# A change to a kernel

A Trainium2 kernel in Tile for eight cores. Each change is traced through the code before it is run; then its result is given, and at the end why.

## The inputs

From the reference program:

~~~python
D_MODEL = 1024
BATCH = 1
SEQ = 256
DEPTH = 1
CHUNK = 64
Q_BLOCK = 128
FOX_HEAD_DIM = 128
N_FOX_HEADS = D_MODEL // FOX_HEAD_DIM
FOX_WIDTH = N_FOX_HEADS * FOX_HEAD_DIM
SGU_GROUP_DIM = 128
N_SGU_GROUPS = D_MODEL // SGU_GROUP_DIM
SGU_WIDTH = N_SGU_GROUPS * SGU_GROUP_DIM
SGU_LEN = 128
D_FF = 4 * D_MODEL
RMS_EPS = 1e-6
LN_EPS = 1e-5
COL_Q = 0
COL_K = COL_Q + FOX_WIDTH
COL_V = COL_K + FOX_WIDTH
COL_F = COL_V + FOX_WIDTH
COL_U = COL_F + N_FOX_HEADS
COL_SV = COL_U + SGU_WIDTH
COL_GA = COL_SV + SGU_WIDTH
COL_GB = COL_GA + D_MODEL
IN_WIDTH = COL_GB + D_MODEL
kernel_name = "fox_gmlp_gated_macaron_block"
_drawn_inputs = setup_float32
def setup_float32(seed: int = 0) -> dict:
    key = jax.random.key(0)
    ks = jax.random.split(key, 24)
    L, D, F = DEPTH, D_MODEL, D_FF
    nrm = lambda k, shape, fan_in: jax.random.normal(k, shape, jnp.float32) * (fan_in ** -0.5)
    gain = lambda k, shape: 1.0 + 0.05 * jax.random.normal(k, shape, jnp.float32)
    return {
        "x": jax.random.normal(ks[0], (BATCH, SEQ, D), jnp.float32),
        "ffn1_pre_g": gain(ks[1], (L, D)),
        "ffn1_w_gate": nrm(ks[2], (L, D, F), D),
        "ffn1_w_up": nrm(ks[3], (L, D, F), D),
        "ffn1_w_down": nrm(ks[4], (L, F, D), F),
        "ffn1_post_g": gain(ks[5], (L, D)),
        "mix_pre_g": gain(ks[6], (L, D)),
        "w_in": nrm(ks[7], (L, D, IN_WIDTH), D),
        "b_forget": jax.random.uniform(ks[8], (L, N_FOX_HEADS), jnp.float32, 2.0, 6.0),
        "sgu_ln_g": gain(ks[9], (L, SGU_WIDTH)),
        "sgu_ln_b": 0.02 * jax.random.normal(ks[10], (L, SGU_WIDTH), jnp.float32),
        "sgu_w_s": nrm(ks[11], (L, N_SGU_GROUPS, SGU_LEN, SGU_LEN), SGU_LEN),
        "sgu_b_s": 1.0 + 0.02 * jax.random.normal(ks[12], (L, N_SGU_GROUPS, SGU_LEN), jnp.float32),
        "w_out": nrm(ks[13], (L, D, D), D),
        "mix_post_g": gain(ks[14], (L, D)),
        "ffn2_pre_g": gain(ks[15], (L, D)),
        "ffn2_w_gate": nrm(ks[16], (L, D, F), D),
        "ffn2_w_up": nrm(ks[17], (L, D, F), D),
        "ffn2_w_down": nrm(ks[18], (L, F, D), F),
        "ffn2_post_g": gain(ks[19], (L, D)),
    }
def setup_float32(seed=0):
    import zlib
    import numpy as np
    out = dict(_drawn_inputs(seed))
    spreads = {}
    factors = {'sgu_ln_g': 2.715, 'sgu_ln_b': 6.899, 'sgu_b_s': 5.957, 'ffn2_post_g': 3.609}
    for name, (base, spread) in spreads.items():
        noise = np.random.default_rng([zlib.crc32(name.encode()), seed]).standard_normal(out[name].shape)
        drawn = base * np.exp(spread * noise) if base else spread * noise
        out[name] = __import__('jax').numpy.asarray(drawn.astype(out[name].dtype))
    for name, factor in factors.items():
        out[name] = (out[name] * factor).astype(out[name].dtype)
    return out
def setup_inputs():
    return {k: jnp.asarray(v).astype(jnp.bfloat16) for k, v in setup_float32(0).items()}
~~~

## The kernel

This version passes the check below. Parts that the changes do not touch are left out, as marked.

~~~python
from concourse import mybir
import concourse.bass as bass
AF = mybir.ActivationFunctionType
OP = mybir.AluOpType
AX = mybir.AxisListType
ET = mybir.EngineType
BF = mybir.dt.bfloat16
F32 = mybir.dt.float32
ALL = ("core_a", "core_b", "hbm")
G8 = [list(range(8))]
Q0, K0, V0, F0, U0, SV0, GA0, GB0 = 0, 1024, 2048, 3072, 3080, 4104, 5128, 6152
NEG = -1.0e30
EPS_HI, EPS_LO = 9.98377799987793e-07, 1.622538547962904e-09
SHIFT = 17.0
E_SHIFT = 24154952.7535753
HALVES = [(0, 128), (128, 128)]
def input_shard_spec():
    return {
        "ffn1_w_gate": (None, None, ALL),
        "ffn1_w_up": (None, None, ALL),
        "ffn1_w_down": (None, ALL, None),
        "ffn2_w_gate": (None, None, ALL),
# ... lines 23 to 31 left out
LAT = {"PE": 0.3, "ACT": 0.2, "DVE": 0.14, "POOL": 0.14, "X": 0.0, "SP": 0.65, "DMA": 0.35}
SELF = {"PE": 0.0, "ACT": 0.15, "DVE": 0.13, "POOL": 0.1, "SP": 0.0, "DMA": 0.0}
BIAS = 1
T0 = 4.3
SLOW = 0.2
FILL = 0.6
NEAR = 0.04
NORM = (False, False)
PEN = 0.1
MIXP = 0.0
TUNE = """
# ... lines 43 to 65 left out
    def __init__(self, engs, fn, deps, lat, bank, prio, name):
        self.engs, self.fn = engs, fn
        self.deps = [e for d in deps if d is not None for e in (d if isinstance(d, list) else [d])]
        self.lat_, self.bank, self.prio, self.name = lat, bank, prio, name
        self.start = None
        self.eng, self.dur = engs[0]
        self.level = 0.0
    @property
    def lat(self):
        return LAT[self.eng] if self.lat_ is None else self.lat_
    def end_for(self, eng):
        if self.eng == eng and eng != "X" and self.lat_ is None:
            return self.start + self.dur + SELF[eng]
        return self.start + self.dur + self.lat
class Bank:
    def __init__(self):
        self.turn = (None, 0.0)
        self.readers = []
        self.idx = None
class Plan:
    def __init__(self, nbanks):
        self.ops = []
        self.nbanks = nbanks
        self.base = 0.0
    def add(self, eng, dur, fn, deps=(), lat=None, bank=None, prio=0.0, name="", reads=(), writes=()):
        engs = [(eng, dur)] if isinstance(eng, str) else list(zip(eng, dur))
        op = Op(engs, fn, deps, lat, bank, prio + self.base, name)
        op.flex = not isinstance(eng, str)
        op.touch = list(reads) + list(writes) + ([bank] if bank is not None else [])
        for b in reads:
            b.readers.append(op)
        self.ops.append(op)
        return op
# ... lines 99 to 178 left out
def DBG(seq):
    pass
def kernel(tc, ins, outs):
    nc = tc.nc
    out = outs[0]
    with tc.sbuf_pool(name="w", bufs=1) as wp, tc.psum_pool(name="ps", bufs=1) as pp:
        cnt = [0]
        def sb(name, shape, dt=BF):
            cnt[0] += 1
            return wp.tile(shape, dt, name=f"{name}_{cnt[0]}")
        banks = [pp.tile([128, 512], F32, name=f"bank{i}") for i in range(8)]
        pid = nc.sync.partition_id()
        x = ins["x"]
        xin = [sb(f"x{h}", [128, 1024]) for h in range(2)]
        nc.sync.dma_start(out=xin[0][:], in_=x[0, 0:128, :])
        GN = ["ffn1_pre_g", "ffn1_post_g", "mix_pre_g", "mix_post_g", "ffn2_pre_g", "ffn2_post_g"]
        g8 = sb("g8", [8, 128])
        nc.scalar.dma_start(out=g8[:], in_=ins[GN[0]][0].rearrange("(c f) -> c f", f=128))
        def alloc_ffn(n):
            return sb(f"wg{n}", [128, 8, 512]), sb(f"wu{n}", [128, 8, 512]), sb(f"wd{n}", [128, 4, 1024])
        xr = sb("xr", [32, 1024])
        def load_xr():
            for off, n in HALVES:
                nc.sync.dma_start(out=xr[off // 8 : (off + n) // 8, :], in_=x[0, bass.ds(pid * (n // 8) + off, n // 8), :])
        def load_ffn(n, big, w):
            wg, wu, wd = w
            for dst, src, k in (
                (wg, ins[f"ffn{n}_w_gate"][0].rearrange("(c p) n -> p c n", p=128), 1),
                (wu, ins[f"ffn{n}_w_up"][0].rearrange("(c p) n -> p c n", p=128), 1),
                (wd, ins[f"ffn{n}_w_down"][0].rearrange("(c p) n -> p c n", p=128), 0),
            ):
                if k:
                    m = 2 if big else 1
                    for i in range(0, 8, m):
                        nc.sync.dma_start(out=dst[:, i : i + m, :], in_=src[:, i : i + m, :])
                        if dst is wg and i == 0:
                            nc.sync.dma_start(out=xin[1][:], in_=x[0, 128:256, :])
                    if big and dst is wg:
                        load_xr()
                else:
                    for i in range(4):
                        nc.sync.dma_start(out=dst[:, i, :], in_=src[:, i, :])
        def late_ffn2():
            gu = []
            for dst, src in ((w2[0], ins["ffn2_w_gate"]), (w2[1], ins["ffn2_w_up"])):
                v = src[0].rearrange("(c p) n -> p c n", p=128)
                gu += [(dst[:, i, :], v[:, i, :]) for i in range(8)]
            v = ins["ffn2_w_down"][0].rearrange("(c p) n -> p c n", p=128)
            return gu, [(w2[2][:, i, o : o + 512], v[:, i, o : o + 512]) for i in range(4) for o in (0, 512)]
        w1 = alloc_ffn(1)
        load_ffn(1, True, w1)
        wi = ins["w_in"][0].rearrange("(c p) n -> p c n", p=128)
        wvsf = sb("wvsf", [128, 8, 257])
        wz = {}
        def load_in(dst, col):
            for i, w in ((0, 2), (2, 2), (4, 2), (6, 2)):
                nc.sync.dma_start(out=dst[:, i : i + w, :], in_=wi[:, i : i + w, bass.ds(pid * 128 + col, 128)])
        with nc.allow_non_contiguous_dma(reason="forget column"):
            nc.sync.dma_start(out=wvsf[:, :, 256:257], in_=wi[:, :, bass.ds(pid + F0, 1)])
        load_in(wvsf[:, :, 0:128], V0)
        load_in(wvsf[:, :, 128:256], SV0)
        COLS = {"q": Q0, "k": K0, "u": U0, "ga": GA0, "gb": GB0}
        for nme in ("q", "k", "u", "ga", "gb"):
            wz[nme] = sb("w" + nme, [128, 8, 128])
        wo = sb("wo", [128, 1024])
        def late_in(nme):
            if nme == "o":
                return [(wo[:, o : o + 512], ins["w_out"][0, :, o : o + 512]) for o in (0, 512)]
            return [(wz[nme][:, i : i + 2, :], wi[:, i : i + 2, bass.ds(pid * 128 + COLS[nme], 128)]) for i in (0, 2, 4, 6)]
        w2 = alloc_ffn(2)
        neghalf = sb("neghalf", [128, 128], F32)
        nc.vector.memset(neghalf[:], -0.5)
        ident = sb("ident", [128, 128])
        nc.vector.memset(ident[:], 0.0)
        nc.gpsimd.affine_select(out=ident[:], in_=ident[:], compare_op=OP.not_equal, fill=1.0, base=0,
                                pattern=[[-1, 128]], channel_multiplier=1)
        identf = sb("identf", [128, 128], F32)
        nc.vector.tensor_copy(identf[:], ident[:])
        warm = sb("warm", [1, 1], F32)
        nc.scalar.activation(out=warm[:], in_=neghalf[0:1, 0:1], func=AF.Erf)
        onesm = sb("onesm", [128, 128])
        nc.vector.memset(onesm[:], 1.0 / 1024)
        neg2 = sb("neg2", [128, 1], F32)
        nc.vector.memset(neg2[:], -2.0)
        ones = sb("ones", [128, 128])
        nc.vector.memset(ones[:], 1.0)
        onesf = sb("onesf", [128, 128], F32)
        nc.vector.memset(onesf[:], 1.0)
        onesnf = sb("onesnf", [128, 128], F32)
        nc.vector.memset(onesnf[:], -1.0)
        cneg = sb("cneg", [128, 1], F32)
        nc.vector.memset(cneg[:], 2.1859234 - SHIFT)
        cbias = sb("cbias", [128, 1], F32)
        nc.vector.memset(cbias[:], -1.5566530323676593)
        Utb = sb("Utb", [128, 128])
        nc.gpsimd.affine_select(out=Utb[:], in_=ones[:], compare_op=OP.is_ge, fill=0.0, base=0,
                                pattern=[[1, 128]], channel_multiplier=-1)
        Rc = sb("Rc", [128, 128])
        nc.vector.tensor_scalar(Rc[:], Utb[:], 1.0, None, op0=OP.subtract)
        mask = sb("mask", [128, 128])
        nc.vector.memset(mask[:], 0.0)
        nc.gpsimd.affine_select(out=mask[:], in_=mask[:], compare_op=OP.is_ge, fill=NEG, base=0,
                                pattern=[[-1, 128]], channel_multiplier=1)
        blk = sb("blk", [128, 128], F32)
        nc.vector.memset(blk[:], 1.0 / 1024)
        nc.gpsimd.affine_select(out=blk[:], in_=blk[:], compare_op=OP.is_ge, fill=0.0, base=0,
                                pattern=[[-8, 16], [0, 8]], channel_multiplier=1)
        nc.gpsimd.affine_select(out=blk[:], in_=blk[:], compare_op=OP.is_ge, fill=0.0, base=7,
                                pattern=[[8, 16], [0, 8]], channel_multiplier=-1)
        sel = sb("sel", [40, 128])
        nc.vector.tensor_copy(sel[32:40, :].rearrange("p (t c) -> p t c", c=8), ident[32:40, 32:40].unsqueeze(1).to_broadcast([8, 16, 8]))
        g40 = sb("g40", [40, 128])
        for i in range(1, 6):
            nc.gpsimd.dma_start(out=g40[i * 8 - 8 : i * 8, :], in_=ins[GN[i]][0].rearrange("(c f) -> c f", f=128))
        ws = sb("ws", [128, 128])
        nc.gpsimd.dma_start(out=ws[:], in_=ins["sgu_w_s"][0, 0])
        lnb = sb("lnb", [128, 128])
        nc.gpsimd.dma_start(out=lnb[:], in_=ins["sgu_ln_b"][0:1, :].to_broadcast([128, 128]))
        lng_bf = sb("lngb", [128, 1])
        bs = sb("bs", [1, 128])
        bfg_bf = sb("bfgb", [128, 1])
        with nc.allow_non_contiguous_dma(reason="small"):
            nc.gpsimd.dma_start(out=lng_bf[:], in_=ins["sgu_ln_g"][0].rearrange("(p o) -> p o", o=1))
            nc.gpsimd.dma_start(out=bs[:], in_=ins["sgu_b_s"][0])
            nc.gpsimd.dma_start(out=bfg_bf[:], in_=ins["b_forget"][:, :].to_broadcast([128, 1]))
        rv, ag, agr, shared = {}, {}, {}, []
        for h in range(2):
            for st_ in range(3):
                if (st_, h) != (2, 1):
                    shp = [128, 8, 128] if st_ == 2 else [128, 2, 8, 64]
                    rv[st_, h] = sb(f"rv{st_}{h}", shp)
                    ag[st_, h] = sb(f"ag{st_}{h}", shp)
                    shared += [rv[st_, h][:], ag[st_, h][:]]
        for q in range(2):
            rv[2, 1, q] = sb(f"rvt{q}", [128, 8, 64])
            ag[2, 1, q] = sb(f"agt{q}", [64, 8, 128])
            shared += [rv[2, 1, q][:], ag[2, 1, q][:]]
        nsem = 24
        for st_ in range(2):
            for h in range(1 if NORM[st_] else 2):
                agr[st_, h] = sb(f"agr{st_}{h}", [128, 8, 16], F32)
                shared.append(agr[st_, h][:])
                nsem += h
        P = Plan(7)
        mm = nc.tensor.matmul
        def pe_t(cols):
            return max(0.03, cols / 1945.0)
        def dve_t(cols):
            return 0.068 + cols / 960.0
        def act_t(cols):
            return 0.07 + cols / 1150.0
        def pool_t(cols):
            return 0.06 + cols / 360.0
        def at(t, name=""):
            return P.add("X", t, None, name=name)
        with tc.collective(replica_groups=G8, shared_outs=shared, sems=nsem) as cc:
            sem_i = [0]
            def bcast(dst, src, kb, deps, pr, slow=0.0, **kw):
                sem = cc.sems[sem_i[0]]
                sem_i[0] += 1
                def fn():
                    cc.remote_dma_broadcast_einops(dst, src, remote_sem=sem, **kw)
                    cc.wait_inc(sem, 16, acquire=[dst])
                return P.add("DMA", kb / 44.0, None, [P.add("POOL", 0.04, fn, deps, lat=0.36 + slow, prio=pr, name="bcast")], prio=pr, name="dma")
            def pow1(dst, src, deps, pr):
                return P.add("POOL", 0.5, lambda: nc.gpsimd.tensor_tensor(
                    out=dst, in0=src, in1=neghalf[0 : src.shape[0], 0:1], op=OP.pow), deps, prio=pr, name="pow")
            I32 = mybir.dt.int32
            def chain(eng, items, deps, pr, reads=()):
                o = None
                for d, f in items:
                    o = P.add(eng, d, f, (list(deps) if o is None else [o]), prio=pr, reads=reads)
                return o
            def rsqrt(shape, v, deps, pr, reads=()):
                ve = nc.vector
                y, yc, h, u, r = (sb(k, shape, F32) for k in ("y", "yc", "h", "u", "r"))
                D = 0.085
                o1 = P.add("DVE", D, lambda: ve.tensor_scalar(y[:].bitcast(I32), v().bitcast(I32), -0.5, 1597463007.0, op0=OP.mult, op1=OP.add),
                           deps, prio=pr, reads=reads)
                o2 = P.add("DVE", D, lambda: ve.tensor_tensor(out=u[:], in0=y[:], in1=y[:], op=OP.mult), [o1], prio=pr)
                o3 = P.add("DVE", D, lambda: ve.tensor_tensor(out=h[:], in0=u[:], in1=v(), op=OP.mult), [o2], prio=pr, reads=reads)
                o4 = P.add("DVE", D, lambda: ve.tensor_scalar(yc[:], y[:], 0.37552075, None, op0=OP.mult), [o1], prio=pr)
                o5 = P.add("DVE", D, lambda: ve.scalar_tensor_tensor(out=u[:], in0=h[:], scalar=-1.25213745 / 0.37552075, in1=h[:], op0=OP.add, op1=OP.mult),
                           [o3], prio=pr)
                o6 = P.add("DVE", D, lambda: ve.scalar_tensor_tensor(out=r[:], in0=u[:], scalar=1.8766169 / 0.37552075, in1=yc[:], op0=OP.add, op1=OP.mult),
                           [o4, o5], prio=pr)
                return r, o6
            epsr = sb("epsr", [2, 128])
            P.base = 30.0
            epsd_ = P.add("DVE", 0.2, lambda: (nc.vector.memset(epsr[:], EPS_LO), nc.vector.memset(epsr[0:1, :], EPS_HI)))
            tg0 = at(2.6)
            tgall = at(8.8)
            GT = sb("GT", [128, 48], F32)
            b = Bank()
            g0 = P.add("PE", 0.05, lambda b=b: mm(banks[b.idx][:, 0:8], lhsT=g8[:], rhs=ident[0:8, 0:8], start=True, stop=True),
                       [tg0], bank=b, prio=60)
            g0e = P.add("DVE", 0.1, lambda b=b: nc.vector.tensor_copy(GT[:, 0:8], banks[b.idx][:, 0:8]), [g0], reads=[b], prio=60)
            b = Bank()
            g1 = P.add("PE", 0.05, lambda b=b: mm(banks[b.idx][:, 0:40], lhsT=g40[:], rhs=ident[0:40, 0:40], start=True, stop=True),
                       [tgall], bank=b)
            GA = sb("GA", [128, 48], F32)
            g1e = P.add("DVE", 0.1, lambda b=b: nc.vector.tensor_copy(GA[:, 8:48], banks[b.idx][:, 0:40]), [g1], reads=[b])
            def halfg():
                nc.vector.tensor_scalar(GA[:, 8:16], GA[:, 8:16], 0.5, None, op0=OP.mult)
                nc.vector.tensor_scalar(GA[:, 40:48], GA[:, 40:48], 0.5, None, op0=OP.mult)
            g2e = P.add("DVE", 0.2, halfg, [g1e])
            gfin = sb("gfin", [128, 128], F32)
            b = Bank()
            g1 = P.add("PE", 0.1, lambda b=b: mm(banks[b.idx][:, 0:128], lhsT=sel[32:40, :], rhs=g40[32:40, :], start=True, stop=True), [tgall], bank=b, prio=-20)
            gfe = P.add("DVE", 0.2, lambda b=b: nc.vector.tensor_scalar(gfin[:], banks[b.idx][:, 0:128], 0.5, None, op0=OP.mult), [g1], reads=[b], prio=-20)
            def gain(i, t):
                return GA[:, i * 8 : i * 8 + 8].unsqueeze(1).to_broadcast([128, t, 8])
            P.base = 0.0
            xT = sb("xT", [128, 8, 256])
            rB1 = sb("rB1", [128, 256], F32)
            xTr, rBr = [], []
            for h in range(2):
                txq = [at(2.8 if h == 0 else 4.45)] * 2
                tx = txq[1]
                es = []
                for q in range(2):
                    b = Bank()
                    def f(b=b, h=h, q=q):
                        for c in range(4):
                            c8 = q * 4 + c
                            mm(banks[b.idx][:, c * 128 : c * 128 + 128], lhsT=xin[h][:, c8 * 128 : c8 * 128 + 128], rhs=ident[:],
                               start=True, stop=True)
                    o = P.add("PE", 0.43, f, [txq[q]], bank=b, prio=50)
                    def e(b=b, h=h, q=q):
                        nc.vector.tensor_tensor(out=xT[:, q * 4 : q * 4 + 4, h * 128 : h * 128 + 128],
                                                in0=banks[b.idx][:].rearrange("p (c t) -> p c t", c=4),
                                                in1=GT[:, q * 4 : q * 4 + 4].unsqueeze(2).to_broadcast([128, 4, 128]), op=OP.mult)
                    def e2(b=b, h=h, q=q):
                        for c in range(4):
                            c8 = q * 4 + c
                            nc.scalar.mul(xT[:, c8, h * 128 : h * 128 + 128], banks[b.idx][:, c * 128 : c * 128 + 128], GT[:, c8 : c8 + 1])
# ... lines 415 to 437 left out
            def f():
                nc.vector.tensor_copy(wsT[:], banks[bW.idx][:, 0:128])
                nc.vector.memset(wsT[64:128, 0:64], 0.0)
            c2 = P.add("DVE", 0.4, f, [c1], reads=[bW])
            bB = Bank()
            def f():
                o = banks[bB.idx][:, 0:128]
                mm(o, lhsT=lnb[:], rhs=wsT[:], start=True, stop=False)
                mm(o, lhsT=ones[0:1, :], rhs=bs[:], start=False, stop=True)
# ... lines 447 to 450 left out
            def f():
                nc.vector.tensor_scalar(Bc[:], banks[bB.idx][:, 0:128], 0.5, None, op0=OP.mult)
                nc.vector.tensor_scalar(lng[:], lng_bf[:], 0.5, None, op0=OP.mult)
                nc.vector.tensor_copy(bfg[:], bfg_bf[:])
# ... lines 455 to 458 left out
            def f():
                for c in range(8):
                    mm(banks[bX.idx][:, c * 32 : c * 32 + 32], lhsT=xr[:, c * 128 : c * 128 + 128], rhs=ident[0:32, 0:32], start=True, stop=True)
# ... lines 462 to 469 left out
            def f():
                nc.vector.tensor_reduce(out=ev0[:], in_=banks[bE.idx][:, 0:256].rearrange("p (t c) -> p t c", c=8), axis=AX.X, op=OP.add)
                nc.vector.tensor_scalar(ev0b[:], ev0[0:1, :], 1e-6, 1e-6, op0=OP.add, op1=OP.mult)
# ... lines 473 to 476 left out
            pr = lambda i: -BIAS * i
            def down_rs(dst, mms, groups, deps, p_, n=128, slow=0.0, split=True):
                tt = n // 8
                np_ = 2 if split else 1
# ... lines 481 to 488 left out
                        def f(bk=bks[bb], bb=bb, kts=kts, gi_=gi_, fin_=fin_, dls=range(dd)):
                            for dl in dls:
                                for k in kts:
                                    mms(banks[bk.idx][:, dl * n : dl * n + n], bb * dd + dl, k,
                                        gi_ == 0 and k == kts[0] and dl == 0, fin_ and k == kts[-1])
# ... lines 494 to 499 left out
                        def e(bk=bks[bb], bb=bb, hd=hd):
                            src = banks[bk.idx][:, 0:256].rearrange("p (d s t) -> p s t d", d=dd, t=tt)
                            d0 = bb * dd % cw
                            dst_ = part[:, bb * dd // cw, :, :, d0 : d0 + dd]
                            if hd["o"].eng == "ACT":
                                nc.scalar.copy(out=dst_, in_=src)
                            else:
                                nc.vector.tensor_copy(dst_, src)
# ... lines 508 to 510 left out
                for k in range(np_):
                    rs.append(bcast(dst[:, k] if split else dst[:], part[:, k].rearrange("p s t c -> p (s t c)"), n / 4 / np_,
                                    evs[k * len(evs) // np_ : (k + 1) * len(evs) // np_], p_ - 0.1 * k, slow, rearrange="R p (S e) -> S p R e"))
                return rs if split else rs[0]
            def ffn(h, chunk, cdeps, rB, rdep, w, wt, dst, stream, slow=0.0):
                wg, wu, wd = w
                n = 128
                p_ = pr(h)
                b0, b1 = Bank(), Bank()
                loc = (lambda m, ft: ((b0, b1)[m], ft * n)) if stream else (lambda m, ft: ((b0, b1)[ft // 2], (2 * m + ft % 2) * n))
                go, upo = [], []
                for m_, (lst, ww, wti) in enumerate(((go, wg, wt[0]), (upo, wu, wt[1]))):
                    for j in range(4):
                        bk = loc(m_, 0 if stream else j)[0]
                        halves = ((0, 8),) if stream else ((0, 4), (4, 8))
                        def f(ww=ww, j=j, m_=m_, ch=(0, 8)):
                            cs, fts = ((2 * j, 2 * j + 1), range(4)) if stream else (range(*ch), (j,))
                            for c in cs:
                                for ft in fts:
                                    b_, o_ = loc(m_, ft)
                                    mm(banks[b_.idx][:, o_ : o_ + n], lhsT=ww[:, c, ft * 128 : ft * 128 + 128], rhs=chunk(c),
                                       start=c == 0 and o_ == 0, stop=c == 7, skip_group_check=True)
                        prev = lst[-1:] + (go[-1:] if m_ and not stream else [])
                        for ch in halves:
                            cd = [cdeps[j // 2 if stream else ch[0] // 4]]
                            o = P.add("PE", (ch[1] - ch[0]) * pe_t(n), lambda f=f, ch=ch: f(ch=ch), cd + [wti[j] if stream else wti[3]] + prev, bank=bk, prio=p_, name="gu")
                            prev = [o]
                        lst.append(o)
                hh = sb("hh", [128, 4, n])
                gs = []
                for k in range(2):
                    gr = sb("gr", [128, 2, n])
                    sg = sb("sg", [128, 2, n])
                    sl = sb("sl", [128, 2, n])
                    gd = go[3] if stream else go[2 * k + 1]
                    ud = upo[3] if stream else upo[2 * k + 1]
                    gps = lambda k=k: banks[loc(0, 2 * k)[0].idx][:, loc(0, 2 * k)[1] : loc(0, 2 * k)[1] + 2 * n].rearrange("p (a t) -> p a t", a=2)
                    if rB is None:
                        b_ = P.add("ACT", act_t(2 * n), lambda gps=gps, sg=sg: nc.scalar.activation(out=sg[:], in_=gps(), func=AF.Sigmoid), [gd], reads=[loc(0, 2 * k)[0]], prio=p_)
                        c_ = P.add("DVE", dve_t(2 * n), lambda gps=gps, sg=sg, sl=sl: nc.vector.tensor_tensor(out=sl[:], in0=gps(), in1=sg[:], op=OP.mult),
                                   [b_], reads=[loc(0, 2 * k)[0]], prio=p_)
                    else:
                        a = P.add("DVE", dve_t(2 * n), lambda gps=gps, gr=gr: nc.vector.tensor_tensor(
                            out=gr[:], in0=gps(), in1=rB.unsqueeze(1).to_broadcast([128, 2, n]), op=OP.mult), [gd, rdep], reads=[loc(0, 2 * k)[0]], prio=p_)
                        b_ = P.add("ACT", act_t(2 * n), lambda gr=gr, sg=sg: nc.scalar.activation(out=sg[:], in_=gr[:], func=AF.Sigmoid), [a], prio=p_)
                        c_ = P.add("DVE", dve_t(n), lambda gr=gr, sg=sg, sl=sl: nc.vector.tensor_tensor(out=sl[:], in0=gr[:], in1=sg[:], op=OP.mult), [b_], prio=p_)
                    gs.append(P.add("DVE", dve_t(2 * n), lambda k=k, sl=sl: nc.vector.tensor_tensor(
                        out=hh[:, 2 * k : 2 * k + 2, :], in0=banks[loc(1, 2 * k)[0].idx][:, loc(1, 2 * k)[1] : loc(1, 2 * k)[1] + 2 * n].rearrange("p (a t) -> p a t", a=2),
                        in1=sl[:], op=OP.mult), [c_, ud], reads=[loc(1, 2 * k)[0]], prio=p_))
                groups = [((0, 1, 2), wt[2][2]), ((3,), wt[2][3])] if stream and h == 0 else [((0, 1, 2, 3), wt[2][3])]
                rs = []
                for q, d_ in enumerate(dst):
                    nq = n // len(dst)
                    def mms(o, d, ft, start, stop, q=q, nq=nq):
                        mm(o, lhsT=wd[:, ft, d * 128 : d * 128 + 128],
                           rhs=hh[:, ft, :] if nq == n else hh[:, ft, :].rearrange("p (s t) -> p s t", s=8)[:, :, q * nq // 8 : (q + 1) * nq // 8],
                           start=start, stop=stop, skip_group_check=True)
                    rs.append(down_rs(d_, mms, groups, gs, p_ - 1.0 * q, nq, slow, stream))
                return rs
            def ew(name, engs, cols, op, out_, a_, b_, deps, p_, reads=()):
                h = {}
                def f():
                    e = nc.vector if h["o"].eng == "DVE" else nc.gpsimd
                    e.tensor_tensor(out=out_(), in0=a_(), in1=b_(), op=op)
                h["o"] = P.add(engs, tuple(dve_t(cols) if e == "DVE" else pool_t(cols) for e in engs), f, deps, prio=p_, reads=reads, name=name)
                return h["o"]
            def bc(r_, t):
                return r_.unsqueeze(2).to_broadcast([128, t, 8])
            DP = ("DVE", "POOL")
            def post(rvt, n, dep, p_, gi, res, resdep, ev, evdep, gnext, xout, norm):
                t = n // 8
                bk, bm = Bank(), Bank()
                o = None
                for k in range(2):
                    def f(k=k):
                        o_ = banks[bk.idx][:, 0:n].rearrange("p (t c) -> p t c", c=8)[:, :, 4 * k : 4 * k + 4]
                        for r in range(8):
                            mm(o_, lhsT=ident[:], rhs=rvt[:, k, r, :].rearrange("p (t c) -> p t c", c=4), start=r == 0 and k == 0, stop=r == 7,
                               skip_group_check=True)
                    o = P.add("PE", 8 * pe_t(n // 2), f, [dep[k], o], bank=bk, prio=p_, name="sum")
                sq = sb("sq", [128, n])
                a = P.add("ACT", act_t(n), lambda: nc.scalar.activation(out=sq[:], in_=banks[bk.idx][:, 0:n], func=AF.Square), [o], prio=p_, reads=[bk])
                sqv = sq[:].rearrange("p (t c) -> p t c", c=8)
                def f():
                    o_ = banks[bm.idx][:, 0:t]
                    mm(o_, lhsT=ones[0 : 2 if ev is None else 1, :], rhs=epsr[:, 0:t] if ev is None else ev, start=True, stop=False)
                    for c in range(8):
                        mm(o_, lhsT=onesm[:], rhs=sqv[:, :, c], start=False, stop=c == 7)
                m = P.add("PE", 0.36, f, [a, evdep, epsd], bank=bm, prio=p_)
                yg = sb("yg", [128, t, 8], F32)
                g = P.add("DVE", dve_t(n), lambda: nc.vector.tensor_tensor(
                    out=yg[:], in0=banks[bk.idx][:, 0:n].rearrange("p (t c) -> p t c", c=8), in1=gain(gi, t), op=OP.mult),
                    [o, g2e], reads=[bk], prio=p_)
                r_, d = rsqrt([128, t], lambda: banks[bm.idx][:, 0:t], [m], p_, [bm])
                xg = sb("xg", [128, 2, t, 4])
                xgv = xg[:].rearrange("p h t c -> p t h c")
                hc = lambda a: a.rearrange("p t (h c) -> p t h c", c=4)
                yn = sb("yn", [128, t, 8], F32)
                q = ew("yn", ("DVE",), n, OP.mult, lambda: yn[:], lambda: yg[:], lambda: bc(r_[:], t), [d, g], p_)
                q2 = ew("xn", ("DVE",), n, OP.add, lambda: xout, lambda: yn[:], lambda: res, [q, resdep], p_)
                evb, ed, r2, rd = pre_stats(xout, n, q2, p_, gnext == 4 and not norm)
                q1 = ew("xg", ("DVE",), n, OP.mult, lambda: xgv, lambda: hc(xout), lambda: GA[:, gnext * 8 : gnext * 8 + 8].rearrange("p (h c) -> p h c", c=4).unsqueeze(1).to_broadcast([128, t, 2, 4]), [q2, g2e], p_ + 0.5)
                return q2, xg, q1, r2, rd, evb, ed
            def final(rvt, n, dep, p_, ev, evdep, res, resdep, dst, ov):
                bk, bm = Bank(), Bank()
                def f():
                    for r in range(8):
                        mm(banks[bk.idx][0:n, 0:128], lhsT=rvt[:, r, :], rhs=ident[:], start=r == 0, stop=r == 7)
                o = P.add("PE", 8 * pe_t(128), f, [dep], bank=bk, prio=p_, name="sum")
                ss = sb("ss", [n, 1], F32)
                junk = sb("junk", [n, 128])
                a = P.add("ACT", 0.1 + act_t(128), lambda: nc.scalar.activation(out=junk[:], in_=banks[bk.idx][0:n, 0:128], func=AF.Square, accum_out=ss[:]),
                          [o], prio=p_, reads=[bk])
                def f():
                    o_ = banks[bm.idx][0:n, 0:1]
                    mm(o_, lhsT=ev, rhs=ones[0 : ev.shape[0], 0:1], start=True, stop=False)
                    mm(o_, lhsT=blk[0:n, 0:n], rhs=ss[:], start=False, stop=True)
                m = P.add("PE", 0.3, f, [a, evdep], bank=bm, prio=p_)
                yg = sb("yg", [n, 128], F32)
                g = P.add("DVE", dve_t(128), lambda: nc.vector.tensor_tensor(out=yg[:], in0=banks[bk.idx][0:n, 0:128], in1=gfin[0:n, :], op=OP.mult),
                          [o, gfe], reads=[bk], prio=p_)
                r_, d = rsqrt([n, 1], lambda: banks[bm.idx][0:n, 0:1], [m], p_, [bm])
                ob = sb("ob", [n, 128])
                o = P.add("DVE", dve_t(128), lambda: nc.vector.scalar_tensor_tensor(out=ob[:], in0=yg[:], scalar=r_[:], in1=res[:], op0=OP.mult, op1=OP.add),
                          [d, g, resdep], prio=p_)
                a4 = bcast(dst[:], ob[:], n / 4, [o], p_, repeat="R p f -> S p R f")
                o = P.add("SP", 0.45, lambda: nc.sync.dma_start(out=ov, in_=dst[:]), [a4], prio=p_)
                P.add("DMA", 0.73 * n / 64, None, [o], prio=p_, lat=2.0, name="out")
            def flip(xv, n, dep, p_):
                bk = Bank()
                o = P.add("PE", 0.3, lambda: mm(banks[bk.idx][0:n, 0:128], lhsT=xv.rearrange("p t c -> p (t c)"), rhs=identf[:], start=True, stop=True),
                          [dep], bank=bk, prio=p_)
                xr_ = sb("xfl", [n, 128], F32)
                return xr_, P.add("ACT", act_t(128), lambda: nc.scalar.copy(out=xr_[:], in_=banks[bk.idx][0:n, 0:128]), [o], reads=[bk], prio=p_)
            def pre_stats(xv, n, dep, p_, want_ev):
                t = n // 8
                bk = Bank()
                sq = sb("sq", [128, n])
                a = P.add("ACT", act_t(n), lambda: nc.scalar.activation(out=sq[:], in_=xv.rearrange("p t c -> p (t c)"), func=AF.Square), [dep], prio=p_)
                sqv = sq[:].rearrange("p (t c) -> p t c", c=8)
                def f():
                    o_ = banks[bk.idx][:, 0:t]
                    mm(o_, lhsT=ones[0:2, :], rhs=epsr[:, 0:t], start=True, stop=False)
                    for c in range(8):
                        mm(o_, lhsT=onesm[:], rhs=sqv[:, :, c], start=False, stop=c == 7)
                m = P.add("PE", 0.36, f, [a, epsd], prio=p_, bank=bk)
                r_, d = rsqrt([128, t], lambda: banks[bk.idx][:, 0:t], [m], p_, [bk])
                evb = sb("evb", [1, t], F32)
                e = want_ev and P.add("DVE", 0.07, lambda: nc.vector.tensor_scalar(evb[:], banks[bk.idx][0:1, 0:t], 1e-6, None, op0=OP.mult), [m], reads=[bk], prio=p_ - 5)
                return evb, e, r_, d
            def chunks(a):
                av = [a[:, k].rearrange("p r (t c) -> p (r t) c", c=4) for k in range(2)]
                return lambda c: av[c // 4][:, :, c % 4]
            kv = {}
            vns = {}
            kTall = sb("kTall", [128, 256])
            def mixer(i, chunk, cdeps, rB, rdeps, wt):
                off, n = HALVES[i]
                pv = pr(i + MIXP)
                bv = Bank()
                ovs = []
                for k in range(2):
                    def f(k=k):
                        for c in range(4 * k, 4 * k + 4):
                            mm(banks[bv.idx][:, 0:257], lhsT=chunk(c), rhs=wvsf[:, c, :], start=c == 0, stop=c == 7)
                    ovs = [P.add("PE", 4 * pe_t(257), f, [cdeps[k], wt["v"]] + ovs, bank=bv, prio=pv, name="vsf")]
                if rB is not None:
                    orr = P.add("PE", 0.1, lambda: mm(banks[bv.idx][0:n, 260:261], lhsT=rB[0:1, :], rhs=onesf[0:1, 0:1], start=False, stop=True, skip_group_check=True),
                                list(rdeps) + ovs, prio=pv, writes=[bv])
                zo = {}
                bz = [Bank(), Bank(), Bank()]
                for j, nme in enumerate(("q", "k", "u", "ga", "gb")):
                    bk, o0 = bz[(0, 0, 1, 2, 2)[j]], (0, n, 0, 0, n)[j]
                    def f(nme=nme, bk=bk, o0=o0, k=0):
                        for c in range(4 * k, 4 * k + 4):
                            mm(banks[bk.idx][:, o0 : o0 + n], lhsT=wz[nme][:, c, :], rhs=chunk(c), start=c == 0 and o0 == 0, stop=c == 7, skip_group_check=True)
                    prev = [os_] if o0 else []
                    for k in range(2):
                        prev = os_ = [P.add("PE", 4 * pe_t(n), lambda f=f, k=k: f(k=k), [cdeps[k], wt[nme]] + prev, bank=bk, prio=pv, name="z")]
                    zo[nme] = (os_, bk, o0)
                def z(nme):
                    _, bk, o0 = zo[nme]
                    return banks[bk.idx][:, o0 : o0 + n]
                vpb = lambda a, b: banks[bv.idx][0:n, a:b]
                sc1 = lambda nm: sb(nm, [n, 1], F32)
                rp, rp7, iv = (sc1(k) for k in ("rp", "rp7", "iv"))
                xf, ax, w, u3, a1, b1, rb1, wa, base, lf, t1 = (sc1(k) for k in ("xf", "ax", "w", "u3", "a1", "b1", "rb1", "wa", "base", "lf", "t1"))
                D = 0.085
                CA, CB, CC, C0 = 0.87751724, -1.6617435174265067, 1.8020962768205706, -2.1859234
                if rB is None:
                    o1 = P.add("DVE", D, lambda: nc.vector.tensor_tensor(out=xf[:], in0=vpb(256, 257), in1=bfg[0:n, :], op=OP.add), ovs + [csgu], reads=[bv], prio=pv)
                    o7 = o0 = ovs
                else:
                    o0 = P.add("DVE", D, lambda: nc.vector.tensor_copy(rp[:], vpb(260, 261)), [orr], reads=[bv], prio=pv)
                    o1 = P.add("DVE", D, lambda: nc.vector.tensor_scalar(xf[:], vpb(256, 257), rp[:], bfg[0:n, :], op0=OP.mult, op1=OP.add), [o0, csgu], reads=[bv], prio=pv)
                    o7 = P.add("DVE", D, lambda: nc.vector.tensor_scalar(rp7[:], rp[:], 0.5 ** 0.5, None, op0=OP.mult), [o0], prio=pv)
                o1a = P.add("ACT", 0.12, lambda: nc.scalar.activation(out=ax[:], in_=xf[:], func=AF.Abs), [o1], prio=pv + 1)
                o2 = P.add("ACT", 0.12, lambda: nc.scalar.activation(out=w[:], in_=ax[:], func=AF.Sigmoid), [o1a], prio=pv + 1)
                sqw = sc1("sqw")
                o2s = P.add("ACT", 0.12, lambda: nc.scalar.activation(out=sqw[:], in_=w[:], func=AF.Square, scale=CA ** 0.5, bias=cbias[0:n, :]), [o2], prio=pv + 1)
                o3 = P.add("DVE", D, lambda: nc.vector.scalar_tensor_tensor(out=u3[:], in0=sqw[:], scalar=CC, in1=w[:], op0=OP.add, op1=OP.mult), [o2s], prio=pv)
                o4 = P.add("ACT", 0.19, lambda: nc.scalar.activation(out=a1[:], in_=u3[:], func=AF.Sigmoid, scale=-1.0, bias=cneg[0:n, :]), [o3], prio=pv + 1)
                ob1 = P.add("POOL", 0.16, lambda: nc.gpsimd.tensor_scalar(t1[:], xf[:], 0.0, C0 - 1.0, op0=OP.min, op1=OP.add), [o1], prio=pv)
                ob2 = P.add("POOL", 0.16, lambda: nc.gpsimd.tensor_scalar(wa[:], w[:], E_SHIFT, None, op0=OP.mult), [o2], prio=pv)
                ob1 = P.add("POOL", 0.16, lambda: nc.gpsimd.tensor_tensor(out=base[:], in0=t1[:], in1=u3[:], op=OP.add), [ob1, o3], prio=pv)
                o5 = P.add("DVE", D, lambda: nc.vector.scalar_tensor_tensor(out=lf[:], in0=a1[:], scalar=wa[:], in1=base[:], op0=OP.mult, op1=OP.add),
                           [ob1, ob2, o4], prio=pv)
                nlb = sb("nlb", [n, 128])
                nll = sb("nll", [n, 128])
                o6 = P.add("ACT", 0.09 + act_t(128), lambda: nc.scalar.mul(nlb[:], onesnf[0:n, :], lf[:]), [o5], prio=pv)
                o6 = P.add("DVE", 0.2, lambda: nc.vector.scalar_tensor_tensor(out=nll[:], in0=onesnf[0:n, :], scalar=lf[:], in1=nlb[:], op0=OP.mult, op1=OP.subtract),
                           [o6], prio=pv)
# ... lines 723 to 735 left out
                def f():
                    nc.gpsimd.tensor_tensor(out=iv[:], in0=rp[:], in1=neg2[0:n, :], op=OP.pow)
                    nc.gpsimd.tensor_scalar(iv[:], iv[:], 4e-5, None, op0=OP.mult)
                s4 = None if rB is None else P.add("POOL", 0.77, f, [o0], prio=pv - 3)
                def f():
                    if rB is None:
                        nc.gpsimd.tensor_scalar(lv[:], mv[:, 1:2], 4e-5, None, op0=OP.add)
                    else:
                        nc.gpsimd.tensor_tensor(out=lv[:], in0=mv[:, 1:2], in1=iv[:], op=OP.add)
                    nc.gpsimd.tensor_tensor(out=lr[:], in0=lv[:], in1=neghalf[0:n, 0:1], op=OP.pow)
# ... lines 746 to 754 left out
                if rB is None:
                    def evict(dst, nme, scale):
                        hd = {}
                        def f():
                            if hd["o"].eng == "ACT":
                                nc.scalar.mul(dst, z(nme), scale)
                            else:
                                nc.vector.tensor_scalar(dst, z(nme), scale, None, op0=OP.mult)
                        hd["o"] = P.add(("ACT", "DVE"), (act_t(n), dve_t(n)), f, zo[nme][0], reads=[zo[nme][1]], prio=pv)
                        return hd["o"]
# ... lines 765 to 790 left out
                W = off + n
                def f():
                    bb = banks[bs_.idx]
                    mm(bb[0:n, 0:W], lhsT=qT[:], rhs=kTall[:, 0:W], start=True, stop=False)
                    if i:
                        for half in (2, 1):
                            mm(bb[0:n, 0:128], lhsT=kv[0][half][:], rhs=Rc[:], start=False, stop=False)
                    mm(bb[0:n, off:W], lhsT=ident[0:n, 0:n], rhs=mask[0:n, 0:n], start=False, stop=False)
                    mm(bb[0:n, off:W], lhsT=nlb[:, 0:n], rhs=Utb[0:n, 0:n], start=False, stop=False)
                    mm(bb[0:n, off:W], lhsT=nll[:, 0:n], rhs=Utb[0:n, 0:n], start=False, stop=True)
# ... lines 801 to 815 left out
                def f():
                    for j in range(i + 1):
                        oj, nj = HALVES[j]
                        mm(banks[bs_.idx][0:nj, 256 + j * n : 256 + j * n + n], lhsT=p[:, oj : oj + nj], rhs=dr[:], start=False, stop=True, skip_group_check=True)
                so4 = P.add("PE", (i + 1) * pe_t(n), f, [so3], prio=pv, writes=[bs_])
                mxp = n
                ph = {}
                def f():
                    src = banks[bs_.idx][0:mxp, 256 : 256 + (i + 1) * n].rearrange("p (a t) -> p a t", t=n)
                    if ph["o"].eng == "ACT":
                        nc.scalar.copy(out=pTb[0:mxp, :, :], in_=src)
                    else:
                        nc.vector.tensor_copy(pTb[0:mxp, :, :], src)
                so5 = ph["o"] = P.add(("DVE", "ACT"), (dve_t((i + 1) * n), act_t((i + 1) * n)), f, [so4], reads=[bs_], prio=pv)
                bo = Bank()
                mo = P.add("PE", pe_t(n), lambda: mm(banks[bo.idx][:, 0:n], lhsT=vn[:], rhs=wsT[:], start=True, stop=True), [s6, csgu], bank=bo, prio=pv)
                mx = sb("mx", [128, n], F32)
                m1 = P.add("DVE", dve_t(n), lambda: nc.vector.scalar_tensor_tensor(
                    out=mx[:], in0=banks[bo.idx][:, 0:n], scalar=lng[:], in1=Bc[:], op0=OP.mult, op1=OP.add), [mo], reads=[bo], prio=pv)
                m2 = ew("m2", DP, n, OP.mult, lambda: mx[:], lambda: mx[:], lambda: ug[:], [m1, uzd], pv)
                def f():
                    for j in range(i + 1):
                        oj, nj = HALVES[j]
                        mm(banks[bo.idx][:, 128 : 128 + n], lhsT=kv[j][0][:], rhs=pTb[0:nj, j, :], start=False, stop=j == i, skip_group_check=True)
                oo = P.add("PE", (i + 1) * pe_t(n), f, [so5, mo] + [kv[j][3] for j in range(i + 1)], prio=pv, writes=[bo])
                mt = sb("mt", [128, n], F32)
                m3 = P.add("DVE", dve_t(n), lambda: nc.vector.tensor_tensor(out=mt[:], in0=banks[bo.idx][:, 128 : 128 + n], in1=sg, op=OP.mult), [oo, ga], reads=[bo], prio=pv)
                mg = sb("mg", [128, n])
                m4 = P.add("DVE", dve_t(n), lambda: nc.vector.tensor_tensor(out=mg[:], in0=mt[:], in1=mx[:], op=OP.add), [m3, m2], prio=pv)
                def mms(o, d, k, start, stop):
                    mm(o, lhsT=wo[:, d * 128 : d * 128 + 128], rhs=mg[:], start=start, stop=stop, skip_group_check=True)
                return down_rs(rv[1, i], mms, [((0,), wt["o"])], [m4], pv, slow=SLOW if i == 0 else 0.0)
            wt1 = [[at(t) for t in ts] for ts in ((3.75, 5.3, 6.1, 6.9), (7.9, 8.73, 9.56, 10.4), (11.3, 12.12, 12.94, 13.76))]
            wtm = {}
            wt2 = [[at(0.0)] * 4 for _ in range(3)]
            spl = [None]
            def late(pieces, issue, move, gdeps):
                gate = P.add("POOL", 0.06, lambda: nc.gpsimd.memset(pieces[0][0][0:1, 0, 0:1] if len(pieces[0][0].shape) == 3 else pieces[0][0][0:1, 0:1], 0.0),
                             gdeps, prio=60, name="gate")
                ds_ = []
                sp = gate
                for d_, s_ in pieces:
                    sp = P.add("SP", issue, lambda d_=d_, s_=s_: nc.sync.dma_start(out=d_, in_=s_), [sp, spl[0]], prio=60, name="ldi")
                    spl[0] = sp
                    ds_.append(P.add("DMA", move, None, [sp], lat=0.95, prio=60, name="ld"))
                return ds_
            flat = lambda xg, k: xg[:, k].rearrange("p t c -> p (t c)")
            row = lambda r: r[:].rearrange("p r t -> p (r t)")
            ok = dict(repeat="R p e -> S p R e")
            for h in range(2):
                off = 128 * h
                own = slice(16 * h, 16 * h + 16)
                (r1,) = ffn(h, lambda c, off=off: xT[:, c, off : off + 128], xTr[h], rB1[:, off : off + 128], rBr[h], w1, wt1, [rv[0, h]], True, SLOW)
                if h == 0:
                    for nme in ("q", "k"):
                        wtm[nme] = late(late_in(nme), 0.457, 0.364, [r1[0].deps[0]])[-1]
                    wtm["v"] = at(17.5)
                x1 = sb("x1", [128, 16, 8], F32)
                x1d, xg, xgd, r_, rd, _, _ = post(rv[0, h], 128, r1, pr(h), 1, xo[:, own, :], xor_, ev0b[:, own], ev0r, 2, x1[:], h == 1 and NORM[0])
                a1 = [bcast(ag[0, h][:, k], flat(xg, k), 16, [xgd], pr(h) - 0.1 * k, SLOW, **ok) for k in range(2)]
                defer = h == 0 or not NORM[0]
                a1r = bcast(agr[0, h][:], r_[:], 8, [rd], pr(h), **ok) if defer else None
                if h == 0:
                    for nme in ("u", "ga", "gb", "o"):
                        wtm[nme] = late(late_in(nme), 0.457 if nme != "o" else 0.379, 0.364, [a1[1].deps[0]])[-1]
                else:
                    gu2, dn2 = late_ffn2()
                    l = late(gu2, 0.379, 0.393, [a1r.deps[0]])
                    wt2[0][0].deps.append(l[7])
                    wt2[1][0].deps.append(l[15])
                    wt2[2][0].deps.append(late(dn2, 0.379, 0.397, [a2A.deps[0]])[-1])
                r2 = mixer(h, chunks(ag[0, h]), a1, row(agr[0, h]) if defer else None, [a1r] if defer else [], wtm)
                p2 = pr(h + MIXP)
                x2 = sb("x2", [128, 16, 8], F32)
                x2d, xg, xgd, r_, rd, evb, ed = post(rv[1, h], 128, r2, p2, 3, x1[:], x1d, None, None, 4, x2[:], h == 1 and NORM[1])
                a2 = [bcast(ag[1, h][:, k], flat(xg, k), 16, [xgd], p2 - 0.1 * k, **ok) for k in range(2)]
                defer = h == 0 or not NORM[1]
                a3 = bcast(agr[1, h][:], r_[:], 8, [rd], p2, **ok) if defer else None
                if h == 0:
                    a2A = a2[1]
                if defer:
                    evr = sb("evr", [1, 16, 8])
                    evd = P.add("DVE", 0.2, lambda evb=evb, evr=evr: nc.vector.tensor_copy(evr[:], evb[:].unsqueeze(2).to_broadcast([1, 16, 8])), [ed], prio=-20)
                    evf = evr[:].rearrange("p t c -> p (t c)")
                if h == 0:
                    (r3,) = ffn(0, chunks(ag[1, 0]), a2, row(agr[1, 0]), a3, w2, wt2, [rv[2, 0]], False)
                    xf, xfd = flip(x2[:], 128, x2d, -20)
                    final(rv[2, 0], 128, r3, pr(0), evf, evd, xf, xfd, ag[2, 0],
                          out[0, 0:128, :].flatten().rearrange("(r p f) -> p r f", r=8, p=128))
                else:
                    rs = ffn(1, chunks(ag[1, 1]), a2, row(agr[1, 1]) if defer else None, a3, w2, wt2, [rv[2, 1, 0], rv[2, 1, 1]], False)
                    for q in range(2):
                        xf, xfd = flip(x2[:, 8 * q : 8 * q + 8, :], 64, x2d, -20)
                        final(rv[2, 1, q], 64, rs[q], pr(1), evf[:, 64 * q : 64 * q + 64] if defer else epsr[:, 0:64], evd if defer else epsd, xf, xfd, ag[2, 1, q],
                              out[0, 128:256, :].flatten().rearrange("(r q p f) -> q p r f", r=8, q=2, p=64)[q])
            seq = P.order(lambda: mm(banks[7][:, 0:128], lhsT=ones[:], rhs=ones[:], start=True, stop=True))
            with tc.manual_schedule(engines={ET.PE, ET.DVE, ET.Activation, ET.Pool, ET.SP}):
                for op in seq:
                    if op.fn is not None:
                        op.fn()
            print("plan", max(o.start + o.dur for o in seq))
            DBG(seq)
~~~

## The check

Each version is built for the chip and then run in the instruction-level simulator with its race detector on. The run must end, and the outputs must be finite and agree with the reference within bounds. A version can fail by a data race, a semaphore race, a deadlock, NaN or inf, wrong values, a read of memory that it has not written, or a refusal by the build. The simulator fills memory that was never written with NaN and refuses most reads of bytes that still belong to an earlier tile. Tile gives a tile its slot at its first write; tiles of one tag take their slots in the order in which the code first writes them, while other ready work may be reordered; a deadlock over slots is found when the kernel is built.

## Change 1, to the kernel above

~~~diff
--- before.py
+++ after.py
@@ -307,11 +307,11 @@
                 if (st_, h) != (2, 1):
                     shp = [128, 8, 128] if st_ == 2 else [128, 2, 8, 64]
                     rv[st_, h] = sb(f"rv{st_}{h}", shp)
-                    ag[st_, h] = sb(f"ag{st_}{h}", shp)
+                    ag[st_, h] = sb(f"ag{st_}{h}", [128, 1024] if st_ == 2 else shp)
                     shared += [rv[st_, h][:], ag[st_, h][:]]
         for q in range(2):
             rv[2, 1, q] = sb(f"rvt{q}", [128, 8, 64])
-            ag[2, 1, q] = sb(f"agt{q}", [64, 8, 128])
+            ag[2, 1, q] = sb(f"agt{q}", [64, 1024])
             shared += [rv[2, 1, q][:], ag[2, 1, q][:]]
         nsem = 24
         for st_ in range(2):
@@ -633,8 +633,8 @@
                 ob = sb("ob", [n, 128])
                 o = P.add("DVE", dve_t(128), lambda: nc.vector.scalar_tensor_tensor(out=ob[:], in0=yg[:], scalar=r_[:], in1=res[:], op0=OP.mult, op1=OP.add),
                           [d, g, resdep], prio=p_)
-                a4 = bcast(dst[:], ob[:], n / 4, [o], p_, repeat="R p f -> S p R f")
-                o = P.add("SP", 0.45, lambda: nc.sync.dma_start(out=ov, in_=dst[:]), [a4], prio=p_)
+                a4 = bcast(dst[:], ob[:], n / 4, [o], p_, repeat="R (t c) f -> S (R t) (c f)", sizes={"c": 8})
+                o = P.add("SP", 0.45, lambda: nc.sync.dma_start(out=ov, in_=dst[:] if n == 128 else dst[:].rearrange("(r t) f -> r t f", r=8)), [a4], prio=p_)
                 P.add("DMA", 0.73 * n / 64, None, [o], prio=p_, lat=2.0, name="out")
             def flip(xv, n, dep, p_):
                 bk = Bank()
@@ -901,13 +901,13 @@
                     (r3,) = ffn(0, chunks(ag[1, 0]), a2, row(agr[1, 0]), a3, w2, wt2, [rv[2, 0]], False)
                     xf, xfd = flip(x2[:], 128, x2d, -20)
                     final(rv[2, 0], 128, r3, pr(0), evf, evd, xf, xfd, ag[2, 0],
-                          out[0, 0:128, :].flatten().rearrange("(r p f) -> p r f", r=8, p=128))
+                          out[0, 0:128, :])
                 else:
                     rs = ffn(1, chunks(ag[1, 1]), a2, row(agr[1, 1]) if defer else None, a3, w2, wt2, [rv[2, 1, 0], rv[2, 1, 1]], False)
                     for q in range(2):
                         xf, xfd = flip(x2[:, 8 * q : 8 * q + 8, :], 64, x2d, -20)
                         final(rv[2, 1, q], 64, rs[q], pr(1), evf[:, 64 * q : 64 * q + 64] if defer else epsr[:, 0:64], evd if defer else epsd, xf, xfd, ag[2, 1, q],
-                              out[0, 128:256, :].flatten().rearrange("(r q p f) -> q p r f", r=8, q=2, p=64)[q])
+                              out[0, 128:256, :].rearrange("(r q t) f -> q r t f", r=8, q=2)[q])
             seq = P.order(lambda: mm(banks[7][:, 0:128], lhsT=ones[:], rhs=ones[:], start=True, stop=True))
             with tc.manual_schedule(engines={ET.PE, ET.DVE, ET.Activation, ET.Pool, ET.SP}):
                 for op in seq:
~~~

### Trace

1. Hunks in order.
 - Hunk 1 changes `ag[2, 0]` from [128, 8, 128] to [128, 1024] and `ag[2, 1, q]` from [64, 8, 128] to [64, 1024]. Bytes per partition stay 2048. `rv` and the stage 0 and 1 tiles keep their shapes.
 - Hunk 2 changes the einops string of the last broadcast, adds `sizes={"c": 8}`, and for n = 64 views the output DMA's source as [8, 8, 1024].
 - Hunk 3 gives the first `final` a plain `out[0, 0:128, :]`.
 - Hunk 4 gives the other two `"(r q t) f -> q r t f"` indexed by q.
 - PSUM banks, semaphore count and tags are untouched.

2. Are the new shapes consumed elsewhere? `ag[2, ...]` appears only in `shared` and as `dst` of `final`. `chunks(ag[0, h])` and `chunks(ag[1, ...])` use stages 0 and 1, which keep `[128, 2, 8, 64]`. No other reader meets the rank change.

3. Does the mapping name the right elements? In `final`, `ob` partition p comes from `flip`, `"p t c -> p (t c)"`, so p = 8t + c, while the free index f is the feature within block c.
 - First half: rank 3, p = 21 gives t = 2, c = 5. The old address was 3·16384 + 21·128 + f = 51840 + f. The new destination is partition 3·16 + 2 = 50, column 640 + f, hence 50·1024 + 640 + f = 51840 + f. These agree.
 - Extremes: rank 0, p = 0 gives row 0, column 0; rank 7, p = 127 gives row 127, columns 896 to 1023.
 - Second half: t runs 0..7 and destination partition is 8R + t. For q = 1, R = 7, t = 7 the output row is 7·16 + 8 + 7 = 127 of the half. The old form (r q p f) gives the same row. As index algebra, all three outputs are right.

4. Is every destination byte written once? For n = 128 each rank fills 16 partitions of 1024 columns, and eight ranks cover 128 partitions. For n = 64 it is eight partitions each, covering 64. Each element has one writer, so the logical layout has no hole or overlap.

5. Does the ordering survive? `cc.wait_inc(sem, 16, acquire=[dst])` still follows the broadcast, with one semaphore from `sem_i` per call. The output DMA depends on `a4` and reads the same `dst`. No increment or wait was removed, and the full count of 16 is still awaited.

6. Can the source side of the broadcast be one access pattern? `ob` is [n, 128], and `(t c)` sits on its partition axis. With c moved beside f, a literal source view has t stepping eight partitions, c stepping one partition, and f stepping one element. The Trainium skill's DMA page states that an SBUF-side non-leading dim that steps partitions is applied inside the row: the data is mis-addressed. At n = 128, c = 1 would then begin 256 bytes after the start, past `ob`'s 256-byte row. The old `R p f -> S p R f` kept p whole and leading. Whether `remote_dma_broadcast_einops` cuts the transfer by c, or accepts `sizes`, is not printed, so this place is not settled alone.

7. Does the output DMA meet the same rule without a helper between? For n = 64 the line is `dst[:].rearrange("(r t) f -> r t f", r=8)`. Its pattern in elements is r: step 8·1024, count 8; t: step 1024, count 8; f: step 1, count 1024. Dim 0 is r, and t steps whole rows in a later dim. The other side has r step 16·1024 and t step 1024, so r and t cannot merge there. Taking dim 0 alone, r = 0, t = 1 reads partition 0 starting 2048 bytes in, just past the 2048-byte row, instead of partition 1. For t = 7 it is 14336 bytes in. The exemption for a destination walked through a shape register does not cover this source.

8. Does the n = 128 output DMA share this? It reads `dst[:]`, [128, 1024], against `out[0, 0:128, :]`; partitions are the sole leading dim. It is legal. A fault in `final` for q = 0 and q = 1 remains.

9. Weighing: indices, coverage and semaphores hold. The partition split in step 7 is an operand that the DMA rule cannot express, and step 6 asks the broadcast for a comparable move. A builder that checks these operands refuses first; one that lowers them literally yields misplaced reads and wrong rows. A splitter inside the builder could rescue both, but nothing printed shows one. The forecast is a refusal at build, with wrong values as the next likeliest result.

Verdict before the run: the build refuses it (chance of passing: 36 in 100).

### Result

The version read memory that it had not written, or went out of bounds.

~~~text
concourse.bass_interp.WorkerFailure: Worker process crashed during simulation: 1 (exit code 1), 2 (exit code 1), 3 (exit code 1), 4 (exit code 1), 6 (exit code 1)
Worker 1 raised ValueError: agt1_53_222: access pattern [[8192, 8], [1, 8192]] at element offset 0, with 2-byte elements, spans bytes [0, 16384) of each partition, counted from the tensor's first byte there, but the tensor's bytes there are [0, 2048). On trn2 a run past the end does not wrap into the next partition: it lands on whatever is allocated after the tensor in the same one. Keep the access inside the tensor, or allocate one tensor that covers the whole range
(The other workers' errors are in this exception's `raised`, and on stderr.)
~~~

## Trying a fix

Step 7 found this fault: `agt1_53_222` is `ag[2, 1, 1]`, and the reported `[[8192, 8], [1, 8192]]` is its `r`, with `t` and `f` merged. Eight DMAs of eight leading partitions, used for both `q`, cure it without changing the new layout.

~~~diff
--- before.py
+++ after.py
@@ -635,5 +635,11 @@
                           [d, g, resdep], prio=p_)
                 a4 = bcast(dst[:], ob[:], n / 4, [o], p_, repeat="R (t c) f -> S (R t) (c f)", sizes={"c": 8})
-                o = P.add("SP", 0.45, lambda: nc.sync.dma_start(out=ov, in_=dst[:] if n == 128 else dst[:].rearrange("(r t) f -> r t f", r=8)), [a4], prio=p_)
+                def fout():
+                    if n == 128:
+                        nc.sync.dma_start(out=ov, in_=dst[:])
+                    else:
+                        for r in range(8):
+                            nc.sync.dma_start(out=ov[r], in_=dst[8 * r : 8 * r + 8, :])
+                o = P.add("SP", 0.45 if n == 128 else 3.6, fout, [a4], prio=p_)
                 P.add("DMA", 0.73 * n / 64, None, [o], prio=p_, lat=2.0, name="out")
             def flip(xv, n, dep, p_):
~~~

Each source is now eight whole rows of 2048 bytes with partitions in dim 0, and `ov[r]` is the matching [8, 1024] block, so no read passes the tile. The sixteen stores cover disjoint output rows and follow the acquired count. The longer planned SP time may shift the order slightly. The remaining risk is the broadcast's `(t c)` split, which the first fault may have hidden; that the output DMA was reached after its wait makes it likely sound. Chance of passing: 82 in 100.

The patched version passed the check.

The run confirms that the stores for n = 64 stay inside their tiles and that all outputs agree; the patched version was not run on a chip. The patch cures the fault and keeps the new layout. It gives up the single store per `q`: eight DMAs replace it, and the plan books 3.6 for the SP step instead of 0.45. The n = 128 store was already sound, and no other printed output DMA needs mending.

## Why change 1 failed

The rule that decides the case is in the Trainium skill's DMA page: a DMA takes the partition of its SBUF side from dim 0 only and applies later steps inside that partition's row. Before the change the tile was `[64, 8, 128]` with the partitions whole and leading, and r was a free axis on the SBUF side, so only the DRAM side stepped over rows.

A chip would be harmed: the skill measures such a pattern on trn2 as building, running and addressing unrelated bytes, so in the second half of the output the rows with t ≥ 1 would be wrong. That was not run here.

The trace in hindsight. Step 7 found the line and the offsets. Step 9 turned this into the wrong forecast: "A builder that checks these operands refuses first". It assumed a build check that nothing printed shows. Step 1 also miscounts: the printed diff has three hunks, and the third holds both changes to the `final` calls.

The DMA page's row on a `(k p) f -> p k f` view says that such a pattern builds and runs but mis-addresses, and that neuron-cc rejects only the plain transposed form. With a run longer than the tile's row, an out-of-bounds read was the outcome to forecast.

Step 6 named a possible second fault in the broadcast with `"R (t c) f -> S (R t) (c f)"`. The patched version keeps that string and `sizes={"c": 8}` and passes, so in the check the helper handles it. How it cuts the transfer is not printed, and a chip run was not made.

To carry over. When a rearrange splits the partition axis of an SBUF tile used in a DMA, compare the bytes that the later dims span with the tile's row, and expect an out-of-bounds access rather than a build refusal where those dims merge into one run that exceeds it, as `t` and `f` do here. Put the split on the DRAM side, or issue one DMA for each block of partitions. A destination walked through a DGE shape register is exempt: it may step partitions in later dims.
